# A change to a kernel

A Trainium2 kernel in raw Bass. Each change is traced through the code before it is run; then its result is given, and at the end why.

## The inputs

From the reference program:

~~~python
D_MODEL = 1024
BATCH = 1
SEQ = 256
DEPTH = 2
GRID_W = 64
CTX_LEN = 256
RMS_EPS = 1e-6
ROPE_BASE = 10000.0
FNET_GROUPS = 4
FNET_GROUP_DIM = 64
FNET_WIDTH = FNET_GROUPS * FNET_GROUP_DIM
NA_HEADS = 12
NA_HEAD_DIM = 64
NA_WIDTH = NA_HEADS * NA_HEAD_DIM
NA_KH = 8
NA_KW = 16
NA_KEYW = 2 * NA_KW
NA_NCB = GRID_W // NA_KW
AB_IN = FNET_WIDTH + 3 * NA_WIDTH
AB_OUT = FNET_WIDTH + NA_WIDTH
RET_HEADS = 4
RET_DK = D_MODEL // RET_HEADS
RET_DV = 2 * RET_DK
RET_QK = RET_HEADS * RET_DK
RET_V = RET_HEADS * RET_DV
RET_IN = 2 * RET_QK + 2 * RET_V
RET_CHUNK = 128
N_EXPERTS = 16
N_GROUPS = 4
EXPERTS_PER_GROUP = N_EXPERTS // N_GROUPS
TOP_K = 2
D_EXPERT = D_MODEL // 2
DEPTH_2 = 1
EPS = 1e-6
ATTN_GROUPS = ((128, 1), (512, 4), (2048, 16))
N_GROUPS_2 = 3
HEADS_PER_GROUP = 8
HEAD_DIM = 64
ATTN_WIDTH = HEADS_PER_GROUP * HEAD_DIM
N_ATTN_HEADS = N_GROUPS_2 * HEADS_PER_GROUP
ATTN_QKV_COLS = N_GROUPS_2 * 3 * ATTN_WIDTH
NUM_BUCKETS = 32
REL_MAX_DISTANCE = 1024
def setup_inputs(seed=0):
    out = dict(first_inputs(seed))
    for name, value in second_inputs(seed + 1).items():
        if name != "x":
            out[name + "_2"] = value
    return out
def setup_inputs(seed=0):
    import zlib
    import numpy as np
    out = dict(_drawn_inputs(seed))
    spreads = {}
    factors = {'na_rpb': 8.0,
     'norm_w_2': 3.946,
     'q_norm_w_2': 8.0,
     'k_norm_w_2': 8.0,
     'rel_bias_2': 3.478,
     'lb_fwd_2': 3.077,
     'lb_bwd_2': 3.207,
     'hg_norm_w_2': 8.0}
    for name, (base, spread) in spreads.items():
        noise = np.random.default_rng([zlib.crc32(name.encode()), seed]).standard_normal(out[name].shape)
        drawn = base * np.exp(spread * noise) if base else spread * noise
        out[name] = jnp.asarray(drawn.astype(out[name].dtype))
    for name, factor in factors.items():
        out[name] = (out[name] * factor).astype(out[name].dtype)
    return out
~~~

## The kernel

This version passes the check below. Parts that the changes do not touch are left out, as marked.

~~~python
from contextlib import ExitStack
import numpy as np
import concourse.bass as bass
from concourse import mybir
F32 = mybir.dt.float32
BF16 = mybir.dt.bfloat16
F32R = mybir.dt.float32r
I32 = mybir.dt.int32
U32 = mybir.dt.uint32
ALU = mybir.AluOpType
ACT = mybir.ActivationFunctionType
AX = mybir.AxisListType
P = 128
D = 1024
KT = D // P
SEQ = 256
T = 2 * SEQ
CTX, LAT = slice(0, SEQ), slice(SEQ, T)
SLOTS = 3
BLK = 4096
# ... lines 21 to 30 left out
EXPERTS = 16
AT_H = 8
# ... lines 33 to 35 left out
HG = 8
CH = 32
# ... lines 38 to 43 left out
B_MIXO = B_ADA1 + 4
# ... lines 45 to 49 left out
B_RETO = B_ADA4 + 8
B_MOE1 = B_RETO + 4
B_IB = B_MOE1 + 48
# ... lines 53 to 61 stand in the diff
    for name, n in parts:
        out[name] = slice(at, at + n)
        at += n
    return out, at
# ... lines 66 to 135 left out
def build(nc, w_all, h0, smalls, rpb, cst_d, ca_d, cb_d, cc_d, sel_d, toep_d, xtok_d, y_d, out_d):
    ctx = ExitStack()
    with ctx:
        def sb(name, cols):
            return ctx.enter_context(nc.sbuf_tensor(name, [P, cols], F32))
        def sem(name):
            return ctx.enter_context(nc.semaphore(name))
        ps = ctx.enter_context(nc.psum_tensor("ps", [P, 8, 512], F32))
# ... lines 144 to 150 stand in the diff
        XT_lo = ctx.enter_context(nc.sbuf_tensor("XT_lo", [P, KT * T], F32R))[:, :].rearrange("p (k t) -> p k t", k=KT)
        cst = sb("cst", CST_N)
        sm = sb("sm", SM_N)
        c2s = sb("c2s", 2 * KT + 32)
        modc = sb("modc", 2 * 96)[:, :].rearrange("p (l m s) -> p l m s", l=2, s=2)
        gains = sb("gains", 4 * 2 * KT)[:, :].rearrange("p (n m s) -> p n m s", n=4, s=2)
        inv_rms = sb("inv_rms", T)
        tiny = sb("tiny", 64)
        eps_col = tiny[:, 32:33]
        tick = ctx.enter_context(nc.sbuf_tensor("tick", [P, 32], mybir.dt.bfloat16))
        with nc.sbuf_tensor("arena", [P, 30400], F32) as arena:
            pass
        with nc.sbuf_tensor("arena_r", [P, 30400], F32R) as arena_r:
            pass
        lower = ctx.enter_context(nc.sbuf_tensor("lower", [P, 16064], F32))
        w_hi, w_lo = (ctx.enter_context(nc.sbuf_tensor(n, [P, BLK], F32R))[:, :].rearrange("p (q c) -> p q c", q=4)
                      for n in ("w_hi", "w_lo"))
        x_hi, x_lo = (ctx.enter_context(nc.sbuf_tensor(n, [P, 2 * D], F32R))[:, :].rearrange("p (b k s) -> p b k s", b=2, k=KT)
                      for n in ("x_hi", "x_lo"))
        last_part = sb("last_part", 30400 - 16064 - 2 * BLK - 2 * 2 * D)
        def area(at, cols):
            assert at + cols <= 30400
            return arena[:, at:at + cols]
        def area_r(at, cols):
            assert at + cols <= 30400
            return arena_r[:, at:at + cols]
# ... lines 177 to 180 left out
        def as_f32(rounded):
            return rounded.bitcast(F32)
# ... lines 183 to 221 left out
        gR = area(14336, 4096).rearrange("p (m t) -> p m t", m=16)
# ... lines 223 to 236 left out
        q_b, g_b, zgA, zgB = z1[:, 2], z1[:, 3], z1[:, 4], z1[:, 5]
# ... lines 238 to 256 left out
        z2 = area(14336, 7168).rearrange("p (m t) -> p m t", m=28)
# ... lines 258 to 273 left out
        w_full = [sem(f"w_full{j}") for j in range(SLOTS)]
        w_free = [sem(f"w_free{j}") for j in range(SLOTS)]
        c2_ready, mod_ready, tick_ready = sem("c2_ready"), sem("mod_ready"), sem("tick_ready")
        nm_sq, nm_ms, nm_std, nm_tmp, nm_x = map(sem, ("nm_sq", "nm_ms", "nm_std", "nm_tmp", "nm_x"))
        nm_lo, dw_hi, dw_lo, dw_used = map(sem, ("nm_lo", "dw_hi", "dw_lo", "dw_used"))
        res_done = sem("res_done")
        dve_step = sem("dve_step")
        mx_mm, mx_ev = sem("mx_mm"), sem("mx_ev")
        fn_mm, fn_ev = sem("fn_mm"), sem("fn_ev")
        bias_ready = sem("bias_ready")
        sx_s, sx_neg, sx_e, sx_p, sx_t, sx_c, sx_o, sx_ev = map(sem, (
            "sx_s", "sx_neg", "sx_e", "sx_p", "sx_t", "sx_c", "sx_o", "sx_ev"))
        MIX_UNITS = 22
        rt_mm, rt_sig, gate_ready, gT_mm, gT_ev, gb_mm, gb_ev = map(sem, (
            "rt_mm", "rt_sig", "gate_ready", "gT_mm", "gT_ev", "gb_mm", "gb_ev"))
        up1, up3, silu_rdy, gated_rdy, hid_rdy, dn_mm, dn_free = map(sem, (
            "up1", "up3", "silu_rdy", "gated_rdy", "hid_rdy", "dn_mm", "dn_free"))
        xt_mm, xt_ev, x_st, sel_rdy, pos_mm, full_rdy, slots_rdy, ix_mm, ix_rdy = map(sem, (
            "xt_mm", "xt_ev", "x_st", "sel_rdy", "pos_mm", "full_rdy", "slots_rdy", "ix_mm", "ix_rdy"))
        f_x, f_xa, f_xd, f_u1, f_u3, f_s, f_h, f_ht, f_he, f_d, f_ya, f_hh, f_cmb, f_cT = map(sem, (
            "f_x", "f_xa", "f_xd", "f_u1", "f_u3", "f_s", "f_h", "f_ht", "f_he", "f_d", "f_ya", "f_hh", "f_cmb", "f_cT"))
        f_c = sem("f_c")
        hi_rdy, lo_rdy, split_used, mr_mm, mr_ev, mt_mm, mt_ev = map(sem, (
            "hi_rdy", "lo_rdy", "split_used", "mr_mm", "mr_ev", "mt_mm", "mt_ev"))
        xg_ld, y_st = ([[sem(f"{n}{i}{j}") for j in range(2)] for i in range(2)] for n in ("xg_ld", "y_st"))
        c_ld = [sem(f"c_ld{i}") for i in range(2)]
# ... lines 300 to 306 stand in the diff
            "lv_rdy", "gs_mm", "pt_rdy", "ho_mm", "ho_ev", "go_rdy", "hn_mm", "hn_std", "hb_mm", "hg_done"))
        lb_e, lb_s, tz_mm, tz_rdy, tz_st = map(sem, ("lb_e", "lb_s", "tz_mm", "tz_rdy", "tz_st"))
        z2_mm, z2_ev, v2_mm, v2_ev = map(sem, ("z2_mm", "z2_ev", "v2_mm", "v2_ev"))
        qn_mm, qn_std, qn_rcp, qn_bc, qn_done = map(sem, ("qn_mm", "qn_std", "qn_rcp", "qn_bc", "qn_done"))
        ya_mm, ya_ev, yb_mm, yb_ev, yo_mm, yo_ev, out_done = map(sem, (
            "ya_mm", "ya_ev", "yb_mm", "yb_ev", "yo_mm", "yo_ev", "out_done"))
# ... lines 313 to 320 stand in the diff
        AT_PAIRS = [(hp, q) for hp in range(AT_H // 2) for q in range(2)]
        AT0 = len(NA_PAIRS)
        def na_q(seg, q):
            return slice(seg * SEQ + q * P, seg * SEQ + (q + 1) * P)
        def half(h):
            return slice(HD * (h % 2), HD * (h % 2) + HD)
        def part_of(n, q, turned, of):
            s = of[:, (n % SLOTS) * BLK:(n % SLOTS + 1) * BLK]
            if turned:
                return s[:, q * 1024:(q + 1) * 1024].rearrange("p (k m) -> p k m", k=2)
            return s.rearrange("p (k m) -> p k m", k=KT)[:, :, q * P:(q + 1) * P]
        def mix_hi(p):
            return mix_w[p % 5].rearrange("p (k m) -> p k m", k=4 if 14 <= p < 16 else 2 if p >= 16 else KT)
        def mix_part(p, of):
            n = B_MIX + p // 4
            if 14 <= p < 16:
                s = of[:, (n % SLOTS) * BLK:(n % SLOTS + 1) * BLK].rearrange("p (k m) -> p k m", k=KT)
                return s[:, 4 * (p - 14):4 * (p - 14) + 4, SEQ:2 * SEQ]
            return part_of(n, p % 4, p >= 16, of)
        def mix_free(p):
# ... lines 341 to 346 stand in the diff
            return buf.rearrange("p (k m) -> p k m", k=2 if p // 4 in RET_V else KT)
        def ret_free(p):
            if p < 4 or p == 32:
                return None
            if p in (33, 34):
                return rp_mm, 32
# ... lines 353 to 358 left out
        def z_piece(p):
            if p < 8:
                return B_IB + p // 4, p % 4, True, area_r((18432 if p < 4 else 14336) + 1024 * (p % 4), 1024)
            if p < 56:
                at = 8192 + 1024 * (p % 4)
                if p >= 40 and p % 4 < 2 or p >= 48:
                    at = 24576 + 1024 * (p % 2)
# ... lines 366 to 400 left out
        def _(sp):
            sp.dma_start(sm[:, :], smalls).then_inc(ld_sm, 16)
            for j in range(SLOTS):
                sp.dma_start(slot(j), w_all[j]).then_inc(w_full[j], 16)
                if j == 0:
                    sp.dma_start(cst[:, :], cst_d).then_inc(ld_cst, 16)
                    sp.dma_start(hT, h0).then_inc(ld_h, 16)
            with sp.Fori(1, N_BLK // SLOTS) as i:
                for j in range(SLOTS):
                    sp.wait_ge(w_free[j], i)
                    sp.dma_start(slot(j), w_all[i * SLOTS + j]).then_inc(w_full[j], 16)
# ... lines 412 to 420 stand in the diff
                nt = 4 if layer == 0 else 2
                pool.wait_ge(ix_rdy, 2 * layer + 1)
                pool.wait_ge(x_st, 64 if layer == 0 else 96)
# ... lines 424 to 440 left out
            for layer in range(2):
                pool.wait_ge(res_done, 2 * layer + 1)
                by_load(pool, layer, gather, ungather)
                pool.wait_ge(res_done, 2 * layer + 2)
# ... lines 445 to 459 left out
        def _(pe):
            def arrive(n):
                pe.wait_ge(w_full[n % SLOTS], 16 * (n // SLOTS + 1))
            def chain(out, pairs):
                for i, (a, b) in enumerate(pairs):
                    last = nc.tensor.matmul(out, a, b, start=(i == 0), stop=(i == len(pairs) - 1))
                return last
            def release(n):
                nc.tensor.matmul(ps[0:32, 7, 0:2], tick[:, 0:32], tick[:, 0:2], start=True, stop=True).then_inc(
                    w_free[n % SLOTS], 1)
# ... lines 470 to 486 left out
            def mod_cols_of(a, bank, after=1):
# ... lines 488 to 490 left out
                at = 8 * (after - 1)
# ... lines 492 to 497 left out
            def three_terms(out, a_hi, a_lo, b_hi, b_lo, first, final):
                for i, (a, b) in enumerate(((a_hi, b_hi), (a_lo, b_hi), (a_hi, b_lo))):
                    last = nc.tensor.matmul(out, a, b, start=(first and i == 0), stop=(final and i == 2))
                return last
# ... lines 502 to 666 left out
            def experts(layer):
# ... lines 668 to 677 left out
                w2 = w[2].rearrange("p (k m) -> p k m", k=4)
# ... lines 679 to 709 left out
            for b in range(5):
                for m in range((4, 4, 4, 2, 0)[b]):
# ... lines 712 to 714 left out
                    w, w2 = mix_hi(unit), mix_part(unit, ring_r)
# ... lines 716 to 754 left out
            for i in range(len(NA_PAIRS) + 3):
                if i < len(NA_PAIRS):
                    seg, hp, q = NA_PAIRS[i]
# ... lines 758 to 767 left out
                    last.then_inc(sx_s, 1)
                if 0 <= i - 2 < len(NA_PAIRS):
# ... lines 770 to 772 left out
                    if u:
                        pe.wait_ge(sx_c, u)
# ... lines 775 to 779 left out
                    last.then_inc(sx_t, 1)
                if i >= 3:
                    u = i - 3
                    seg, hp, q = NA_PAIRS[u]
                    n = 4 if seg else 2
                    pe.wait_ge(sx_c, u + 1)
                    if u >= 2:
                        pe.wait_ge(sx_ev, u - 1)
                    for kt in range(n):
                        for e in range(2):
                            h = 2 * hp + e
                            last = nc.tensor.matmul(ps[half(e), 6 + u % 2, 0:P], Vt[:, kt, h * HD:(h + 1) * HD],
# ... lines 792 to 806 stand in the diff
            mod_rows_of(9, 5)
            mod_cols_of(8, 6)
            mod_cols_of(9, 6)
# ... lines 810 to 821 left out
            for b in range(12):
                n = B_RET + b
                for m in range(4):
                    if unit >= 4:
                        pe.wait_ge(rp_ev, unit - 3)
# ... lines 827 to 837 left out
                    else:
                        pe.wait_ge(dw_lo, DW_RET + unit + 1)
                        w, w2 = ret_hi(unit), part_of(n, m, False, ring_r)
# ... lines 841 to 861 left out
            for h in range(RET_H):
# ... lines 863 to 876 left out
                chain(ps[:, 4, 0:SEQ], [(ones, sqR[:, m]) for m in range(4)]).then_inc(rn_mm, 1)
# ... lines 878 to 881 left out
            for b in range(4):
                arrive(B_RETO + b)
                w = slot(B_RETO + b, "p (k m) -> p k m", k=16)
# ... lines 885 to 892 stand in the diff
            by_load(pe, 1, routed, dense)
            norm(4)
            norm(5)
            def z_tile(p, out, between=None):
                w, w2 = z_hi(p), z_part(p, ring_r)
                for k in range(KT):
                    last = three_terms(out, w[:, k], w2[:, k], z_x[:, k], XT_lo[:, k, LAT], k == 0, k == KT - 1)
# ... lines 900 to 904 left out
            for b in range(2):
                for tt in range(2):
                    for k in range(KT):
                        if b == 0 and tt == 0:
                            pe.wait_ge(nm_lo, LO_Z + k + 1)
                        if tt == 0 and k % 2 == 0:
                            pe.wait_ge(dw_lo, DW_Z + 4 * b + k // 2 + 1)
# ... lines 912 to 1001 left out
            for b in range(10):
                for hf in range(2):
# ... lines 1004 to 1006 left out
                    if b < 7:
                        for m in range(2):
                            if 1 <= 2 * u + m <= 4:
                                gla_spread(2 * u + m - 1)
                            elif 2 * u + m == 5:
                                pe.wait_ge(hg_done, 4)
                            pe.wait_ge(dw_lo, DW_Z + 56 + 2 * u + m + 1)
                            last = z_tile(56 + 2 * u + m, ps[:, u % 6, m * SEQ:(m + 1) * SEQ])
                        last.then_inc(z2_mm, 1)
                        if u >= 3:
                            sum_heads(u - 3)
                    else:
                        if u == 14:
                            sum_heads(11)
                        for k in range(KT):
# ... lines 1022 to 1024 left out
                            if hf == 0 and k % 2 == 0:
                                pe.wait_ge(dw_lo, DW_Z + 56 + p + 1)
                            last = z_rows(56 + p, k, hf, ps[:, u % 6, :])
                            if hf == 1 and k % 2 == 1 and k < KT - 1:
                                last.then_inc(dw_used, 1)
                        last.then_inc(z2_mm, 1)
# ... lines 1031 to 1036 stand in the diff
                    if i:
                        pe.wait_ge(sx_neg, AT0 + i)
                    for g in range(AT_G):
                        for e in range(2):
                            last = nc.tensor.matmul(ps[:, 2 * e + g // 2, (g % 2) * SEQ:(g % 2 + 1) * SEQ],
                                                    z2[half(e), 4 + 8 * g + hp, q * P:(q + 1) * P],
                                                    z2[half(e), 8 + 8 * g + hp, :], start=True, stop=True)
                    last.then_inc(sx_s, 1)
                if i >= 3:
                    u = i - 3
                    hp, q = AT_PAIRS[u]
                    pe.wait_ge(sx_c, AT0 + u + 1)
                    if u:
                        pe.wait_ge(sx_ev, AT0 + u)
# ... lines 1051 to 1057 left out
                    last.then_inc(sx_o, 1)
                if 0 <= i - 2 < len(AT_PAIRS):
                    u = i - 2
                    pe.wait_ge(sx_p, AT0 + u + 1)
                    for t in range(12):
# ... lines 1063 to 1095 stand in the diff
                a, b = NORM_COLS[i]
                if i == 0:
                    act.wait_ge(ld_h, 16)
                elif i < 5:
                    act.wait_ge(res_done, i)
                else:
                    act.wait_ge(nm_tmp, NORM_AT[5])
                for k in range(KT):
                    nc.scalar.activation(XT[:, k, a:b], hT[:, k, a:b], ACT.Square).then_inc(nm_sq, 1)
                act.wait_ge(nm_ms, i + 1)
                nc.scalar.activation(inv_rms[:, 0:b - a], ps[:, 7, 0:b - a], ACT.Sqrt, bias=eps_col, scale=1.0 / D).then_inc(nm_std, 1)
# ... lines 1107 to 1236 left out
            for u in range(22):
                act.wait_ge(mx_mm, u + 1)
# ... lines 1239 to 1252 left out
            for n, (seg, f) in enumerate((s, f) for s in range(2) for f in range(2)):
                act.wait_ge(fn_mm, 2 * n + 1)
                nc.scalar.activation(acs[:, 0], ps[:, 4, :].rearrange("p (t c) -> p t c", t=2), ACT.Copy).then_inc(fn_ev, 1)
# ... lines 1256 to 1261 stand in the diff
                    n2 = 2 * T if NA_PAIRS[u][0] else 2 * SEQ
                    act.wait_ge(sx_t, u + 1)
                    if u >= 2:
                        act.wait_ge(sx_o, u - 1)
                    nc.scalar.activation(probsT0[:, u % 2, 0:n2], ps[:, 4:6, :].rearrange("p b k -> p (b k)")[:, 0:n2],
                                         ACT.Copy).then_inc(sx_c, 1)
                if i < len(NA_PAIRS):
                    nk = T if NA_PAIRS[i][0] else SEQ
                    act.wait_ge(sx_neg, i + 1)
                    if i >= 2:
                        act.wait_ge(sx_t, i - 1)
                    for e in range(2):
                        last = nc.scalar.activation(probs0[:, i % 2, e, 0:nk], ps[:, 2 * (i % 2) + e, 0:nk], ACT.Exp,
# ... lines 1275 to 1280 stand in the diff
            norm_out(1)
            router(0)
            by_load(act, 0, routed, dense)
# ... lines 1284 to 1290 left out
            def ret_split(p):
                n = B_RET + p // 4
                if p % 4 == 0:
                    act.wait_ge(w_full[n % SLOTS], 16 * (n // SLOTS + 1))
                if ret_free(p):
                    act.wait_ge(*ret_free(p))
                nc.scalar.activation(ret_hi(p), part_of(n, p % 4, p // 4 in RET_V, ring), ACT.Copy).then_inc(dw_hi, 1)
# ... lines 1298 to 1345 left out
            def z_split(p):
                n, q, turned, buf = z_piece(p)
                if q == 0:
                    act.wait_ge(w_full[n % SLOTS], 16 * (n // SLOTS + 1))
                if z_free(p):
                    act.wait_ge(*z_free(p))
                nc.scalar.activation(z_hi(p), z_part(p, ring), ACT.Copy).then_inc(dw_hi, 1)
# ... lines 1353 to 1389 left out
            act.wait_ge(hn_mm, HG)
            nc.scalar.activation(r8, ps[0:HG, 6, 0:SEQ], ACT.Sqrt, bias=eps_col[0:HG], scale=1.0 / P).then_inc(hn_std, 1)
            for p in range(59, 61):
                z_split(p)
            for u in range(20):
                act.wait_ge(z2_mm, u + 1)
                src = ps[:, u % 6, :]
                if u < 2:
                    nc.scalar.activation(z2[:, 2 * u:2 * u + 2], src.rearrange("p (m t) -> p m t", m=2), ACT.Silu).then_inc(z2_ev, 1)
                elif u < 14:
                    nc.scalar.activation(z2[:, 2 * u:2 * u + 2], src.rearrange("p (m t) -> p m t", m=2), ACT.Copy)
                    if u >= 4:
                        act.wait_ge(qn_mm, u - 3)
                    nc.scalar.activation(sq2[:, u % 2], src, ACT.Square).then_inc(z2_ev, 1)
                else:
# ... lines 1405 to 1410 stand in the diff
                            z_split(p)
# ... lines 1412 to 1417 stand in the diff
                    if i >= 4:
                        act.wait_ge(sx_o, AT0 + i - 3)
                    nc.scalar.activation(probsT2, ps[:, 4:7, :].rearrange("p b k -> p (b k)"), ACT.Copy).then_inc(sx_c, 1)
                if i < len(AT_PAIRS):
                    act.wait_ge(sx_neg, AT0 + i + 1)
                    for e in range(2):
                        p2 = probs2[i % 3][:, e]
# ... lines 1425 to 1433 stand in the diff
            def link(ins):
                steps[0] += 1
                ins.then_inc(dve_step, 1)
                dve.wait_ge(dve_step, steps[0])
            def mods_out(a, bank, at=0):
                dve.wait_ge(mt_mm, 12 if a == 10 else a + 1)
                layer, m = a // 12, 4 * (a % 12)
                nc.vector.tensor_tensor(modc[:, layer, m:m + 4], ps[:, bank, at:at + 8].rearrange("p (m s) -> p m s", s=2),
                                        sm[:, SM["ada_b"]][:, 48 * layer + m:48 * layer + m + 4].unsqueeze(2).broadcast_to([P, 4, 2]),
                                        ALU.add).then_inc(mt_ev, 1)
# ... lines 1444 to 1515 left out
            def routed(layer):
# ... lines 1517 to 1524 left out
                at, val, top = rt2[:, 0:n16], rt2[:, 64:64 + n16], rt2[:, 128:128 + n16]
# ... lines 1526 to 1669 left out
            def mix_split(p):
                dve.wait_ge(dw_hi, p + 1)
                nc.vector.tensor_tensor(mix_part(p, ring_r), mix_part(p, ring), as_f32(mix_hi(p)), ALU.subtract).then_inc(dw_lo, 1)
            mix_split(0)
            dve.wait_ge(mod_ready, 1)
            for k in range(KT):
# ... lines 1676 to 1681 left out
                nc.vector.tensor_tensor(XT_lo[:, k], XT[:, k], as_f32(mix_x[:, k]), ALU.subtract).then_inc(nm_lo, 1)
# ... lines 1683 to 1686 left out
            for q in range(2):
# ... lines 1688 to 1690 left out
                bias_rdy = nc.vector.tensor_tensor(b, b, ca[:, CA["shut"]].unsqueeze(1).broadcast_to(shape), ALU.add)
                for p in (range(12, 16), range(16, 20))[q]:
                    mix_split(p)
# ... lines 1694 to 1699 stand in the diff
                    dve.wait_ge(sx_s, i + 1)
                    nc.vector.tensor_reduce(stat[:, 8 * i:8 * i + 2], ps[:, 2 * (i % 2):2 * (i % 2) + 2, 0:nk], AX.X, ALU.max,
                                            negate=True).then_inc(sx_neg, 1)
                if 0 <= i - 1 < len(NA_PAIRS):
                    u = i - 1
                    nk = T if NA_PAIRS[u][0] else SEQ
# ... lines 1706 to 1710 left out
                    last.then_inc(sx_p, 1)
                if i >= 3:
                    u = i - 3
# ... lines 1714 to 1720 stand in the diff
                    last = nc.vector.scalar_tensor_tensor(part, ps[:, m % 4, seg * SEQ:(seg + 1) * SEQ],
                                                          modc[:, 0, 16 + m, seg:seg + 1], part, ALU.mult, ALU.add)
                last.then_inc(mx_ev if m < 7 else res_done, 1)
# ... lines 1724 to 1726 left out
            def norm_lo(i, k, seg, n, hi):
# ... lines 1728 to 1731 left out
                nc.vector.tensor_tensor(XT_lo[:, k, seg * SEQ:(seg + 1) * SEQ], part, as_f32(hi[:, k]), ALU.subtract).then_inc(nm_lo, 1)
            def ret_split(p):
                n = B_RET + p // 4
                dve.wait_ge(dw_hi, DW_RET + p + 1)
                nc.vector.tensor_tensor(part_of(n, p % 4, p // 4 in RET_V, ring_r), part_of(n, p % 4, p // 4 in RET_V, ring),
                                        as_f32(ret_hi(p)), ALU.subtract).then_inc(dw_lo, 1)
# ... lines 1738 to 1742 left out
            for k in range(KT):
                nc.vector.tensor_tensor(XT[:, k, CTX], hT[:, k, CTX], inv_rms[:, CTX], ALU.mult).then_inc(nm_tmp, 1)
# ... lines 1745 to 1780 left out
            for h in range(RET_H):
                if h == 0:
                    dve.wait_ge(rp_mm, 48)
# ... lines 1784 to 1799 left out
                g = gR[:, 4 * h:4 * h + 4]
                link(nc.vector.tensor_tensor(g, g, irR.unsqueeze(1).broadcast_to([P, 4, SEQ]), ALU.mult))
                nc.vector.tensor_tensor(g, g, oR, ALU.mult).then_inc(rn_rdy, 1)
                for a in range(max(16, 15 + 2 * h), 17 + 2 * h):
# ... lines 1804 to 1812 stand in the diff
            def z_split(*ps_):
                for p in ps_:
                    dve.wait_ge(dw_hi, DW_Z + p + 1)
                    nc.vector.tensor_tensor(z_part(p, ring_r), z_part(p, ring), as_f32(z_hi(p)), ALU.subtract).then_inc(dw_lo, 1)
            norm(4)
            dve.wait_ge(nm_tmp, NORM_AT[5])
            z_split(*range(4))
            norm(5)
            for k in range(KT):
                dve.wait_ge(nm_x, NORM_AT[4] + k + 1)
                nc.vector.tensor_tensor(XT_lo[:, k, LAT], XT[:, k, LAT], as_f32(z_x[:, k]), ALU.subtract).then_inc(nm_lo, 1)
            z_split(*range(4, 12))
            def gla_decay(d):
                dve.wait_ge(z1_ev, 4 * (d + 1))
                for h in range(HG):
                    at = 8 * d + h
# ... lines 1829 to 1866 left out
            def gla_levels(d):
# ... lines 1868 to 1873 left out
                for n, x, first in ((L2K, bc, 2 * d), (L2Q, lf, 2 - 2 * d)):
                    of = x[:, d].rearrange("p h (j c t) -> p (h j) c t", j=2, t=CH)[:, :, first:first + 2]
# ... lines 1876 to 1912 left out
            for h in range(HG):
# ... lines 1914 to 1925 left out
                nc.vector.tensor_tensor(diag, diag, mrg.rearrange("p (k x) -> p k x", k=2), ALU.add).then_inc(pt_rdy, 1)
# ... lines 1927 to 1933 left out
            for i in range(HG // 2):
                dve.wait_ge(hb_mm, i + 1)
                g2 = g_b[:, 2 * i:2 * i + 2]
                nc.vector.tensor_tensor(g2, g2, ps[:, 6, :].rearrange("p (e t) -> p e t", e=2), ALU.mult).then_inc(hg_done, 1)
# ... lines 1938 to 1944 stand in the diff
                dve.wait_ge(qn_bc, v + 1)
                w = (tiny[:, 40:43] if v % 4 < 2 else sm[:, SM["kn"]])[:, v // 4:v // 4 + 1]
                z = z2[:, 4 + 2 * v:6 + 2 * v]
# ... lines 1948 to 1953 stand in the diff
                    dve.wait_ge(ld_bias2[i % 4], 32 * (i // 4 + 1))
                    if i >= 3:
                        dve.wait_ge(sx_t, AT0 + i - 2)
# ... lines 1957 to 1960 left out
                    last.then_inc(sx_neg, 1)
                if 0 <= i - 1 < len(AT_PAIRS):
                    u = i - 1
                    dve.wait_ge(sx_e, AT0 + u + 1)
# ... lines 1965 to 1969 left out
                if i >= 3:
                    u = i - 3
                    hp, q = AT_PAIRS[u]
# ... lines 1973 to 1986 stand in the diff
def columns_of(v):
    return np.ascontiguousarray(v.reshape(-1, P).T)
def weight_blocks(w, rows, cols):
    k, m = w.shape
    b = w.reshape(k // rows, rows // P, P, m // cols, cols)
    return b.transpose(0, 3, 2, 1, 4).reshape(-1, P, rows // P * cols)
def kernel(**inputs):
# ... lines 1994 to 1998 left out
    blocks = [ada[0], weight_blocks(a["mixab_w_in"][0], D, 512), ada[1], weight_blocks(a["mixab_w_out"][0], D, 512), ada[2]]
    def expert_blocks(layer):
        w1 = a["moe_w1"][layer].reshape(EXPERTS, KT, P, 512).transpose(0, 2, 1, 3).reshape(EXPERTS, P, BLK)
        w3 = a["moe_w3"][layer].reshape(EXPERTS, KT, P, 2, 256).transpose(0, 2, 3, 1, 4).reshape(EXPERTS, P, BLK)
        w2 = a["moe_w2"][layer].reshape(EXPERTS, 4, P, D).transpose(0, 2, 1, 3).reshape(EXPERTS, P, BLK)
# ... lines 2004 to 2007 left out
    qk = rw[:, :2048].reshape(D, 8, 2, 2, 64).transpose(0, 1, 3, 2, 4).reshape(D, 2048)
    blocks.append(weight_blocks(qk, D, 512))
    blocks.append(weight_blocks(rw[:, 2048:], D, 512))
    blocks.append(ada[4])
    blocks.append(weight_blocks(a["ret_w_out"][0], 2048, 256))
    blocks.append(expert_blocks(1))
# ... lines 2014 to 2021 stand in the diff
    rows = lambda v: np.broadcast_to(v.reshape(1, -1), (P, v.size))
    c2 = np.stack([columns_of(a["c_ctx"]), columns_of(a["c"][0])], -1).reshape(P, 2 * KT)
    rel = np.zeros((P, 24), a["rel_bias_2"].dtype)
# ... lines 2025 to 2037 left out
    args = {k: nc.dram_tensor(k, v.shape, F32, kind="ExternalInput").ap() for k, v in arrays.items()}
    args["toep_d"] = nc.dram_tensor("toep_d", (24, 512), F32, kind="Internal").ap()
    args["xtok_d"] = nc.dram_tensor("xtok_d", (T, D), F32, kind="Internal").ap()
    args["y_d"] = nc.dram_tensor("y_d", (EXPERTS * P, D), F32, kind="Internal").ap()
    args["out_d"] = nc.dram_tensor("out_d", (P, KT, SEQ), F32, kind="ExternalOutput").ap()
# ... lines 2043 to 2045 left out
~~~

## The check

Each version is built for the chip and then run in the instruction-level simulator with its race detector on. The run must end, and the outputs must be finite and agree with the reference within bounds. A version can fail by a data race, a semaphore race, a deadlock, NaN or inf, wrong values, a read of memory that it has not written, or a refusal by the build. The simulator fills memory that was never written with NaN and refuses most reads of bytes that still belong to an earlier tile. The race detector takes semaphore waits and drains, with what follows from them, as order. Queue order serves between TensorE's matmuls and transposes, except in the row-tile case below; on another engine it does not order a compute instruction's write after an earlier compute instruction's read, whatever the distance. It also counts as data races, when nothing orders them, two engines on one PSUM bank and 32-partition quadrant, reads included; two matmuls from different row tiles of one tiling mode into one bank and quadrant; and two Pool instructions in which different Q7 cores both read or both write the same 16 partitions, the cores being counted from each operand's start partition. A wait on an engine's compute instruction covers its earlier compute instructions. Most reads of SBUF or PSUM bytes last written under another tensor's name are refused, padding included.

## Change 1, to the kernel above

~~~diff
--- before.py
+++ after.py
@@ -53,9 +53,9 @@
 B_Z1 = B_IB + 2
 B_Z2 = B_Z1 + 12
 B_V2 = B_Z2 + 7
-B_PA = B_V2 + 3
-B_PB = B_PA + 1
-B_WO = B_PB + 2
+B_PB = B_V2 + 3
+B_PA = B_PB + 2
+B_WO = B_PA + 1
 N_BLK = B_WO + 2
 def columns(*parts):
     at, out = 0, {}
@@ -144,7 +144,10 @@
         with nc.sbuf_tensor("ring", [P, SLOTS * BLK], F32) as ring:
             pass
         ring_r = ctx.enter_context(nc.sbuf_tensor("ring_r", [P, SLOTS * BLK], F32R))
-        hT = sb("hT", KT * T)[:, :].rearrange("p (k t) -> p k t", k=KT)
+        with nc.sbuf_tensor("hT", [P, KT * T], F32) as hT_:
+            pass
+        hT = hT_[:, :].rearrange("p (k t) -> p k t", k=KT)
+        hT_r = ctx.enter_context(nc.sbuf_tensor("hT_r", [P, KT * T], F32R))[:, :].rearrange("p (k t) -> p k t", k=KT)
         with nc.sbuf_tensor("XT", [P, KT * T], F32) as XT_:
             pass
         XT = XT_[:, :].rearrange("p (k t) -> p k t", k=KT)
@@ -300,7 +303,7 @@
         rp_mm, rp_ev, rope_done, lg_ready, dk_arg, dk_exp, dk_rdy, rs_mm, rs_rdy, ro_mm, ro_ev, rn_mm, rn_std, rn_rdy = \
             map(sem, ("rp_mm", "rp_ev", "rope_done", "lg_ready", "dk_arg", "dk_exp", "dk_rdy", "rs_mm", "rs_rdy",
                       "ro_mm", "ro_ev", "rn_mm", "rn_std", "rn_rdy"))
-        y_mm, y_ev = sem("y_mm"), sem("y_ev")
+        xo_hi = sem("xo_hi")
         z1_mm, z1_ev, ib_mm, ib_ev = map(sem, ("z1_mm", "z1_ev", "ib_mm", "ib_ev"))
         f_rdy, lf_rdy, b_rdy, e_rdy = map(sem, ("f_rdy", "lf_rdy", "b_rdy", "e_rdy"))
         lv_rdy, gs_mm, pt_rdy, ho_mm, ho_ev, go_rdy, hn_mm, hn_std, hb_mm, hg_done = map(sem, (
@@ -313,8 +316,8 @@
         def slot(n, pattern=None, **kw):
             s = ring[:, (n % SLOTS) * BLK:(n % SLOTS + 1) * BLK]
             return s.rearrange(pattern, **kw) if pattern else s
-        DW_RET, DW_Z = 20, 20 + 48
-        LO_RET, LO_Z = KT, KT + 2 * KT
+        DW_MO, DW_RET, DW_Z, DW_LAST = 20, 28, 76, 76 + 96
+        LO_MO, LO_RET, LO_Z, LO_G, LO_AT, LO_ZG = 8, 16, 32, 40, 48, 52
         NORM_AT = [0, KT, 2 * KT, 4 * KT, 5 * KT, 6 * KT, 7 * KT]
         NORM_COLS = [(0, T), (0, T), (0, T), (SEQ, T), (SEQ, T), (SEQ, T)]
         NA_PAIRS = [(seg, hp, q) for seg in (1, 0) for hp in range(NA_H // 2) for q in range(2)]
@@ -341,6 +344,40 @@
             if p < 5:
                 return None
             return mx_mm, {19: 18}.get(p, p - 4)
+        mo_x = area_r(7168, 4096).rearrange("p (k t) -> p k t", k=KT)
+        mo_w = [area_r(at, 1024).rearrange("p (k m) -> p k m", k=KT) for at in (13312, 14336, 15360, 11264, 12288)]
+        def mixo_free(p):
+            if p < 3:
+                return None
+            return (sx_s, len(NA_PAIRS) // 2) if p < 5 else (mx_mm, MIX_UNITS + p - 4)
+        g_hi, g_lo = hT_r[:, :, CTX], hT_r[:, :, LAT]
+        at_hi, at_lo = XT_lo[:, 0:4, CTX], XT_lo[:, 4:KT, CTX]
+        zg_hi, zg_lo = hT_r[:, :, CTX], hT_r[:, :, LAT]
+        def last_hi(p):
+            if p < 8 and p % 6 < 2:
+                return XT_lo[:, :, SEQ + p % 6 * P:SEQ + p % 6 * P + P]
+            at = 1024 * (p % 4 - 2) if p in (2, 3) else 1024 * (p - 2) if p < 6 else 1024 * (p % 4)
+            if 12 <= p < 16:
+                at = (12288, 26112, 27648, 4608)[p - 12]
+            return area_r(at, 1024).rearrange("p (k m) -> p k m", k=4 if 8 <= p < 12 else KT)
+        def last_part(p, of):
+            if p < 8:
+                return part_of(B_PB + p // 4, p % 4, False, of)
+            if p >= 12:
+                return part_of(B_WO + (p - 12) // 4, p % 4, False, of)
+            s = of[:, (B_PA % SLOTS) * BLK:(B_PA % SLOTS + 1) * BLK].rearrange("p (k m) -> p k m", k=4)
+            return s[:, :, (p - 8) * SEQ:(p - 7) * SEQ]
+        def last_free(p):
+            n = len(AT_PAIRS)
+            if p < 2:
+                return z2_mm, 20
+            if p < 6:
+                return sx_neg, AT0 + n
+            if p < 12:
+                return yb_mm, p - 5
+            if p < 16:
+                return (sx_o, AT0 + n) if p == 15 else (sx_t, AT0 + n)
+            return ya_mm, 2 * (p - 15)
         RET_V = range(4, 8)
         def ret_hi(p):
             buf = ret_w[p % 4 if p < 32 else 4 + (p - 32) % 3]
@@ -412,9 +449,10 @@
             for n in range(N_BLK - (N_BLK - SLOTS) % SLOTS, N_BLK):
                 sp.wait_ge(w_free[n % SLOTS], n // SLOTS)
                 sp.dma_start(slot(n), w_all[n]).then_inc(w_full[n % SLOTS], 16)
-            sp.wait_ge(yo_ev, KT)
-            sp.dma_start(out_d, XT[:, :, LAT]).then_inc(out_done, 16)
-            sp.wait_ge(out_done, 16)
+            for a, b in ((0, 4), (4, 7), (7, KT)):
+                sp.wait_ge(yo_ev, b)
+                sp.dma_start(out_d[:, a:b], XT[:, a:b, LAT]).then_inc(out_done, 16)
+            sp.wait_ge(out_done, 48)
         @block.gpsimd
         def _(pool):
             def gather(layer):
@@ -792,15 +830,20 @@
                                                     probsT0[:, u % 2, (e * n + kt) * P:(e * n + kt + 1) * P],
                                                     start=(kt == 0), stop=(kt == n - 1))
                     last.then_inc(sx_o, 1)
-            pe.wait_ge(sx_ev, len(NA_PAIRS))
             for b in range(2):
-                arrive(B_MIXO + b)
-                w = slot(B_MIXO + b, "p (k m) -> p k m", k=KT)
                 for m in range(4):
                     u = 4 * b + m
                     if u >= 4:
                         pe.wait_ge(mx_ev, MIX_UNITS + u - 3)
-                    chain(ps[:, u % 4, :], [(w[:, k, m * P:(m + 1) * P], XT[:, k]) for k in range(KT)]).then_inc(mx_mm, 1)
+                    pe.wait_ge(dw_lo, DW_MO + u + 1)
+                    w, w2 = mo_w[u % 5], part_of(B_MIXO + b, m, False, ring_r)
+                    for k in range(KT):
+                        if u == 0:
+                            pe.wait_ge(nm_lo, LO_MO + k + 1)
+                        last = three_terms(ps[:, u % 4, :], w[:, k], w2[:, k], mo_x[:, k], XT_lo[:, k], k == 0, k == KT - 1)
+                    last.then_inc(mx_mm, 1)
+                if b == 0:
+                    pe.wait_ge(sx_ev, len(NA_PAIRS))
                 release(B_MIXO + b)
             norm(1)
             mod_rows_of(8, 4)
@@ -885,8 +928,8 @@
                 for m in range(2):
                     u = 2 * b + m
                     if u >= 4:
-                        pe.wait_ge(y_ev, u - 3)
-                    chain(ps[:, u % 4, 0:SEQ], [(w[:, k, m * P:(m + 1) * P], gR[:, k]) for k in range(16)]).then_inc(y_mm, 1)
+                        pe.wait_ge(rp_ev, 48 + u - 3)
+                    chain(ps[:, u % 4, 0:SEQ], [(w[:, k, m * P:(m + 1) * P], gR[:, k]) for k in range(16)]).then_inc(rp_mm, 1)
                 release(B_RETO + b)
             norm(3)
             router(1)
@@ -1031,6 +1074,23 @@
                 release(B_Z2 + b)
             pe.wait_ge(qn_done, 12)
             pe.wait_ge(z2_ev, 20)
+            def last_tile(p, out, x_hi, x_lo, first_x=None, tile=slice(0, P)):
+                w, w2 = last_hi(p), last_part(p, ring_r)
+                pe.wait_ge(dw_lo, DW_LAST + p + 1)
+                n = 4 if 8 <= p < 12 else KT
+                for k in range(n):
+                    if first_x is not None:
+                        pe.wait_ge(nm_lo, first_x + k + 1)
+                    last = three_terms(out, w[:, k, tile], w2[:, k, tile], x_hi[:, k], x_lo[:, k], k == 0, k == n - 1)
+                return last
+            def gated_tile(m):
+                if m >= 4:
+                    pe.wait_ge(yb_ev, m - 3)
+                if m == 0:
+                    pe.wait_ge(sx_neg, AT0 + len(AT_PAIRS))
+                last_tile(m, ps[:, m % 4, 0:SEQ], g_hi, g_lo, LO_G if m == 0 else None).then_inc(yb_mm, 1)
+                if m % 4 == 3:
+                    release(B_PB + m // 4)
             for i in range(len(AT_PAIRS) + 3):
                 if i < len(AT_PAIRS):
                     hp, q = AT_PAIRS[i]
@@ -1063,33 +1123,21 @@
                         last = nc.tensor.transpose(ps[:, 4 + t // 4, t % 4 * P:(t % 4 + 1) * P],
                                                    probs2[u % 3][:, t // 6, t % 6 * P:(t % 6 + 1) * P], ident)
                     last.then_inc(sx_t, 1)
+                if i >= len(AT_PAIRS):
+                    gated_tile(i - len(AT_PAIRS))
             pe.wait_ge(sx_ev, AT0 + len(AT_PAIRS))
-            arrive(B_PA)
-            w = slot(B_PA, "p (k m) -> p k m", k=4)
+            for m in range(3, 8):
+                gated_tile(m)
+            pe.wait_ge(sx_c, AT0 + len(AT_PAIRS))
             for m in range(8):
-                if m >= 4:
-                    pe.wait_ge(ya_ev, m - 3)
-                chain(ps[:, m % 4, 0:SEQ], [(w[:, k, m * P:(m + 1) * P], z2[:, k]) for k in range(4)]).then_inc(ya_mm, 1)
+                if m >= 3:
+                    pe.wait_ge(ya_ev, m - 2)
+                last_tile(8 + m // 2, ps[:, 4 + m % 3, 0:SEQ], at_hi, at_lo, LO_AT if m == 0 else None,
+                          slice(m % 2 * P, m % 2 * P + P)).then_inc(ya_mm, 1)
             release(B_PA)
             for m in range(8):
-                if m % 4 == 0:
-                    arrive(B_PB + m // 4)
-                    w = slot(B_PB + m // 4, "p (k m) -> p k m", k=KT)
-                if m >= 2:
-                    pe.wait_ge(yb_ev, m - 1)
-                chain(ps[:, 4 + m % 2, 0:SEQ],
-                      [(w[:, k, (m % 4) * P:(m % 4 + 1) * P], g_b[:, k]) for k in range(KT)]).then_inc(yb_mm, 1)
-                if m % 4 == 3:
-                    release(B_PB + m // 4)
-            pe.wait_ge(yb_ev, KT)
-            for m in range(8):
-                if m % 4 == 0:
-                    arrive(B_WO + m // 4)
-                    w = slot(B_WO + m // 4, "p (k m) -> p k m", k=KT)
-                if m >= 4:
-                    pe.wait_ge(yo_ev, m - 3)
-                chain(ps[:, m % 4, 0:SEQ],
-                      [(w[:, k, (m % 4) * P:(m % 4 + 1) * P], zgA[:, k]) for k in range(KT)]).then_inc(yo_mm, 1)
+                pe.wait_ge(*((yo_ev, m - 3) if m >= 4 else (yb_ev, KT)))
+                last_tile(12 + m, ps[:, m % 4, 0:SEQ], zg_hi, zg_lo, LO_ZG if m == 0 else None).then_inc(yo_mm, 1)
         @block.scalar
         def _(act):
             def norm_in(i):
@@ -1256,6 +1304,20 @@
                 rows_out(4 + n, 6 + n % 2)
                 act.wait_ge(fn_mm, 2 * n + 2)
                 nc.scalar.activation(XT[:, f, seg * SEQ:(seg + 1) * SEQ], ps[:, 5, 0:SEQ], ACT.Copy).then_inc(fn_ev, 1)
+            def mixo_split(p):
+                n = B_MIXO + p // 4
+                if p % 4 == 0:
+                    act.wait_ge(w_full[n % SLOTS], 16 * (n // SLOTS + 1))
+                if mixo_free(p):
+                    act.wait_ge(*mixo_free(p))
+                nc.scalar.activation(mo_w[p % 5], part_of(n, p % 4, False, ring), ACT.Copy).then_inc(dw_hi, 1)
+            def mixo_x(k):
+                if k < 2:
+                    act.wait_ge(fn_ev, 8)
+                    act.wait_ge(sx_s, len(NA_PAIRS) // 2)
+                else:
+                    act.wait_ge(sx_ev, len(NA_PAIRS) // 2 + 2 * (k - 1))
+                nc.scalar.activation(mo_x[:, k], XT[:, k], ACT.Copy).then_inc(xo_hi, 1)
             for i in range(len(NA_PAIRS) + 2):
                 if 0 <= i - 2 < len(NA_PAIRS):
                     u = i - 2
@@ -1275,6 +1337,15 @@
                                                     bias=stat[:, 8 * i + e:8 * i + e + 1],
                                                     accum_out=stat[:, 8 * i + 2 + e:8 * i + 3 + e])
                     last.then_inc(sx_e, 1)
+                if i in (12, 14, 16, 18, 20):
+                    mixo_split(i // 2 - 6)
+                if i in (13, 15):
+                    mixo_x((i - 13) // 2)
+                if i >= 17 and i % 2:
+                    mixo_x((i - 13) // 2)
+            mixo_x(7)
+            for p in range(5, 8):
+                mixo_split(p)
             norm_in(1)
             rows_out(8, 4)
             rows_out(9, 5)
@@ -1405,6 +1476,9 @@
                     nc.scalar.activation(v2[:, (u - 14) // 2, u % 2], src, ACT.Copy).then_inc(z2_ev, 1)
                 for p in (range(61 + 2 * u, 63 + 2 * u) if u < 14 else range(0)):
                     z_split(p)
+                if 4 <= u < 12:
+                    act.wait_ge(hg_done, HG // 2)
+                    nc.scalar.activation(g_hi[:, u - 4], g_b[:, u - 4], ACT.Copy).then_inc(xo_hi, 1)
                 if u in (14, 16):
                     for p in range(89 + 4 * ((u - 14) // 2), 93 + 4 * ((u - 14) // 2)):
                         if p < 96:
@@ -1412,6 +1486,17 @@
                 if u == 13:
                     act.wait_ge(qn_mm, 12)
                     nc.scalar.activation(rr2, ps[0:48, 6, 0:SEQ], ACT.Sqrt, bias=eps_col[0:48], scale=1.0 / HD).then_inc(qn_std, 1)
+            def last_split(p):
+                n = B_PB + p // 4 if p < 8 else B_PA if p < 12 else B_WO + (p - 12) // 4
+                if p % 4 == 0:
+                    act.wait_ge(w_full[n % SLOTS], 16 * (n // SLOTS + 1))
+                act.wait_ge(*last_free(p))
+                nc.scalar.activation(last_hi(p), last_part(p, ring), ACT.Copy).then_inc(dw_hi, 1)
+            def attended_hi(hp):
+                act.wait_ge(sx_ev, AT0 + 2 * hp + 2)
+                nc.scalar.activation(at_hi[:, hp], z2[:, hp], ACT.Copy).then_inc(xo_hi, 1)
+            last_split(0)
+            last_split(1)
             for i in range(len(AT_PAIRS) + 2):
                 if i >= 3:
                     act.wait_ge(sx_t, AT0 + i - 2)
@@ -1425,9 +1510,23 @@
                         last = nc.scalar.activation(p2, p2, ACT.Exp, scale=-1.0, bias=stat2[:, 8 * i + e:8 * i + e + 1],
                                                     accum_out=stat2[:, 8 * i + 2 + e:8 * i + 3 + e])
                     last.then_inc(sx_e, 1)
+                if i in (5, 7, 9):
+                    attended_hi((i - 5) // 2)
+                if i >= len(AT_PAIRS):
+                    last_split(i - len(AT_PAIRS) + 2)
             act.wait_ge(sx_t, AT0 + len(AT_PAIRS))
             act.wait_ge(sx_o, AT0 + len(AT_PAIRS) - 1)
             nc.scalar.activation(probsT2, ps[:, 4:7, :].rearrange("p b k -> p (b k)"), ACT.Copy).then_inc(sx_c, 1)
+            last_split(4)
+            last_split(5)
+            attended_hi(3)
+            for p in range(6, 16):
+                last_split(p)
+            for m in range(8):
+                act.wait_ge(yb_ev, KT + m + 1)
+                nc.scalar.activation(zg_hi[:, m], zgA[:, m], ACT.Copy).then_inc(xo_hi, 1)
+                if m % 2:
+                    last_split(16 + m // 2)
         @block.vector
         def _(dve):
             steps = [0]
@@ -1694,6 +1793,14 @@
             bias_rdy.then_inc(bias_ready, 1)
             for a in range(4, 8):
                 mods_out(a, 3)
+            def mixo_split(p):
+                n = B_MIXO + p // 4
+                dve.wait_ge(dw_hi, DW_MO + p + 1)
+                nc.vector.tensor_tensor(part_of(n, p % 4, False, ring_r), part_of(n, p % 4, False, ring), as_f32(mo_w[p % 5]),
+                                        ALU.subtract).then_inc(dw_lo, 1)
+            def mixo_x(k):
+                dve.wait_ge(xo_hi, k + 1)
+                nc.vector.tensor_tensor(XT_lo[:, k], XT[:, k], as_f32(mo_x[:, k]), ALU.subtract).then_inc(nm_lo, 1)
             for i in range(len(NA_PAIRS) + 3):
                 if i < len(NA_PAIRS):
                     nk = T if NA_PAIRS[i][0] else SEQ
@@ -1714,7 +1821,14 @@
                     seg, hp, q = NA_PAIRS[u]
                     dve.wait_ge(sx_o, u + 1)
                     nc.vector.tensor_copy(XT[:, 2 + hp, na_q(seg, q)], ps[:, 6 + u % 2, 0:P]).then_inc(sx_ev, 1)
+                if i in (13, 15, 17, 19, 21):
+                    mixo_split((i - 13) // 2)
+                if i in (14, 16) or i >= 18 and i % 2 == 0:
+                    mixo_x((i - 14) // 2)
+            mixo_x(7)
             for m in range(8):
+                if m < 3:
+                    mixo_split(5 + m)
                 dve.wait_ge(mx_mm, MIX_UNITS + m + 1)
                 for seg in range(2):
                     part = hT[:, m, seg * SEQ:(seg + 1) * SEQ]
@@ -1804,9 +1918,9 @@
                     mods_out(a, 6)
             mods_out(23, 6)
             for m in range(8):
-                dve.wait_ge(y_mm, m + 1)
+                dve.wait_ge(rp_mm, 48 + m + 1)
                 nc.vector.scalar_tensor_tensor(hT[:, m, LAT], ps[:, m % 4, 0:SEQ], modc[:, 1, 16 + m, 1:2], hT[:, m, LAT],
-                                               ALU.mult, ALU.add).then_inc(y_ev if m < 7 else res_done, 1)
+                                               ALU.mult, ALU.add).then_inc(rp_ev if m < 7 else res_done, 1)
             norm(3)
             router(1)
             by_load(dve, 1, routed, dense)
@@ -1938,7 +2052,12 @@
                 if i in (1, 2):
                     z_split(58 + i)
             link(nc.vector.tensor_scalar(tiny[:, 40:43], sm[:, SM["qn"]], -0.125, None, ALU.mult))
-            z_split(*range(61, 89))
+            for p in range(61, 89):
+                z_split(p)
+                if 69 < p < 86 and p % 2 == 0:
+                    k = (p - 70) // 2
+                    dve.wait_ge(xo_hi, KT + k + 1)
+                    nc.vector.tensor_tensor(g_lo[:, k], g_b[:, k], as_f32(g_hi[:, k]), ALU.subtract).then_inc(nm_lo, 1)
             dve.wait_ge(qn_std, 1)
             nc.vector.reciprocal(rr2, rr2).then_inc(qn_rcp, 1)
             for v in range(12):
@@ -1948,6 +2067,17 @@
                 nc.vector.scalar_tensor_tensor(z, z, w, ps[:, 6, :].rearrange("p (m t) -> p m t", m=2),
                                                ALU.mult, ALU.mult).then_inc(qn_done, 1)
                 z_split(*{0: (89,), 1: (90,), 2: (91, 92), 6: (93,), 7: (94,), 8: (95,)}.get(v, ()))
+            def last_split(p):
+                dve.wait_ge(dw_hi, DW_LAST + p + 1)
+                nc.vector.tensor_tensor(last_part(p, ring_r), last_part(p, ring), as_f32(last_hi(p)), ALU.subtract).then_inc(dw_lo, 1)
+            def attended_lo(hp):
+                dve.wait_ge(xo_hi, 2 * KT + hp + 1)
+                nc.vector.tensor_tensor(at_lo[:, hp], z2[:, hp], as_f32(at_hi[:, hp]), ALU.subtract).then_inc(nm_lo, 1)
+            def gated_out(m):
+                dve.wait_ge(yb_mm, m + 1)
+                nc.vector.tensor_tensor(zgB[:, m], zgB[:, m], ps[:, m % 4, 0:SEQ], ALU.mult).then_inc(yb_ev, 1)
+            last_split(0)
+            last_split(1)
             for i in range(len(AT_PAIRS) + 3):
                 if i < len(AT_PAIRS):
                     dve.wait_ge(sx_s, AT0 + i + 1)
@@ -1973,14 +2103,33 @@
                     dve.wait_ge(sx_o, AT0 + u + 1)
                     part = z2[:, hp, q * P:(q + 1) * P]
                     nc.vector.tensor_tensor(part, part, ps[:, 7, 0:P], ALU.mult).then_inc(sx_ev, 1)
+                if i in (6, 8, 10):
+                    attended_lo((i - 6) // 2)
+                if 8 <= i < 10:
+                    last_split(i - 6)
+            last_split(4)
+            last_split(5)
+            attended_lo(3)
+            for m in range(8):
+                gated_out(m)
+                if m < 6:
+                    last_split(6 + m)
+            for p in range(12, 16):
+                last_split(p)
+            def summed_lo(m):
+                dve.wait_ge(xo_hi, 2 * KT + 4 + m + 1)
+                nc.vector.tensor_tensor(zg_lo[:, m], zgA[:, m], as_f32(zg_hi[:, m]), ALU.subtract).then_inc(nm_lo, 1)
             for m in range(8):
                 dve.wait_ge(ya_mm, m + 1)
-                nc.vector.tensor_tensor(zgA[:, m], zgA[:, m], ps[:, m % 4, 0:SEQ], ALU.mult).then_inc(ya_ev, 1)
-            dve.wait_ge(ya_ev, KT)
-            for m in range(8):
-                dve.wait_ge(yb_mm, m + 1)
-                link(nc.vector.tensor_tensor(zgB[:, m], zgB[:, m], ps[:, 4 + m % 2, 0:SEQ], ALU.mult))
+                nc.vector.tensor_tensor(zgA[:, m], zgA[:, m], ps[:, 4 + m % 3, 0:SEQ], ALU.mult).then_inc(ya_ev, 1)
+                if m:
+                    summed_lo(m - 1)
+                dve.wait_ge(ya_ev, m + 1)
                 nc.vector.tensor_tensor(zgA[:, m], zgA[:, m], zgB[:, m], ALU.add).then_inc(yb_ev, 1)
+                if m % 2 and m > 1:
+                    last_split(16 + m // 2 - 1)
+            summed_lo(KT - 1)
+            last_split(19)
             for m in range(8):
                 dve.wait_ge(yo_mm, m + 1)
                 nc.vector.tensor_tensor(XT[:, m, LAT], hT[:, m, LAT], ps[:, m % 4, 0:SEQ], ALU.add).then_inc(yo_ev, 1)
@@ -2014,8 +2163,8 @@
     w2 = weight_blocks(a["w_in_2"][0], D, 512)
     order = [16, 17, 12, 13, 14, 15, 10, 11, 18, 19, 20, 21, 22, 23, 9, 0, 1, 3, 4, 6, 7, 2, 5, 8]
     blocks.append(w2[order])
+    blocks.append(weight_blocks(a["w_proj_b_2"][0], D, 512))
     blocks.append(weight_blocks(a["w_proj_a_2"][0], 512, D))
-    blocks.append(weight_blocks(a["w_proj_b_2"][0], D, 512))
     blocks.append(weight_blocks(a["w_out_2"][0], D, 512))
     w_all = np.concatenate(blocks)
     h0 = np.concatenate([a["ctx"][0], a["x"][0]]).T.reshape(KT, P, T).transpose(1, 0, 2)
~~~

### Trace

1. Hunks in order.
 - The block order becomes V2, PB (2 blocks), PA (1), WO (2), and `kernel` appends its blocks to match.
 - `hT` becomes an F32 view whose bytes are allocated again as `hT_r` in F32R.
 - `y_mm`/`y_ev` go; `xo_hi` is added.
 - The constants DW_* (20, 28, 76, 172) and LO_* (8, 16, 32, 40, 48, 52) are set.
 - New buffers: `mo_x`, `mo_w`, `g_hi/g_lo`, `at_hi/at_lo`, `zg_hi/zg_lo`, `last_hi`.
 - SP stores the output in three pieces.
 - PE: mix-out, PB, PA and WO become three-term products; RETO uses `rp_mm`/`rp_ev`.
 - ACT and DVE gain the matching splits and copies.

2. Blocks. B_PB = B_V2+3, B_PA = B_PB+2, B_WO = B_PA+1, total unchanged. The appended order is PB, PA, WO. WO's two blocks take the slots of the PB blocks three places earlier, which `release(B_PB + m // 4)` frees. Consistent.

3. Mix-out counts. There are 24 NA pairs, so `sx_s` is awaited at 12. `dw_lo` before it is 20 (mix pieces 0..19), and `nm_lo` is 8 from the mix input. PE unit 0 waits `dw_lo` 21 and `nm_lo` 9..16.
 - ACT issues split 0 at i=12 and DVE takes it at i=13. ACT issues x0 at i=13 and DVE takes it at i=14.
 - x2 waits `sx_ev` 14, the pairs seg 0, hp 0. DVE gives that at its i=16 and ACT asks at its i=17; DVE uses `xo_hi` 3 at i=18. No cycle.
 - Last: x7 waits `sx_ev` 24, and DVE takes it after its loop, when `sx_ev` 24 was already issued.
 - Splits 5..7 wait `mx_mm` 23..25, which units 0..2 give; DVE handles them at m=0..2 before waiting on `mx_mm`. For m=0, split 5 needs unit 0, already possible. This closes.

4. Does mix-out write PSUM banks 0..3 too early, now that `sx_ev` is awaited later? The scores are read by DVE's reduce and ACT's Exp. PE has passed `sx_c` 24 before issuing the last PV product, and ACT issues that copy after the last Exp. Bank 7 is written by `release`, which follows `pe.wait_ge(sx_ev, len(NA_PAIRS))`. Ordered. Whether every arena range of `mo_x` (7168..11264) and `mo_w` (11264..16384) is dead by then rests on left-out lines.

5. RETO: `rp_mm` ends at 48, and units give 49..56; DVE waits `48 + m + 1`. PE at u=4 waits `rp_ev` 49, which DVE's m=0 gives, provided `rp_ev` is 48 beforehand. PE's printed loop uses `rp_ev, unit - 3` with 48 units. This closes as far as the lines are printed.

6. Last stage counts. `xo_hi`: 8 from mix-out, 8 for g, 4 for attended, 8 for summed; DVE waits KT+k+1, 16+hp+1 and 20+m+1, agreeing. `nm_lo`: 8+8+16+8 = 40 = LO_G, then 48 = LO_AT, 52 = LO_ZG.
 - `dw_lo`: 76+96 = 172 = DW_LAST. Twenty further pieces are split by both engines in order: 0, 1, 2, 3, 4, 5, then 6..11, 12..15, 16..19.
 - DVE's 16..18 come at m=3, 5, 7 and 19 at the end; ACT's come at m=1, 3, 5, 7. Piece 16 waits `ya_mm` 2, piece 19 `ya_mm` 8.

7. Can the gated tiles hang? PE i=8 issues tile 0 after `sx_neg` AT0+8, with pieces 0 and 1 split before the loop. Tile 2 at i=10 needs piece 2: ACT i=8, DVE i=8. Piece 6 waits `yb_mm` 1, which tile 0 gives. Tile 4 waits `yb_ev` 1, from `gated_out(0)` after pieces 4, 5 and `attended_lo(3)`; that last needs `sx_ev` AT0+8, given at DVE's i=10. No cycle. PA uses banks 4..6 after `sx_c` AT0+8, and m=3 waits `ya_ev` 1. Ordered.

8. The name `last_part` is rebound from a tensor to a function; the tensor's allocation is already entered in the stack. Harmless.

9. Who writes and reads the bytes of `hT_r`? `g_hi, g_lo = hT_r[:, :, CTX], hT_r[:, :, LAT]`, and `zg_hi, zg_lo` are the same. The context half of `hT` has no printed reader after the second layer. The latent half is different. Is it still wanted after z?
 - DVE, around pieces 70..84, runs `nc.vector.tensor_tensor(g_lo[:, k], g_b[:, k], as_f32(g_hi[:, k]), ALU.subtract)` for k = 0..7. That covers all 8×256 latent columns of the residual.
 - Later `summed_lo(m)` writes `zg_lo[:, m]`, the same columns, for m = 0..7.
 - The last loop is unchanged: `nc.vector.tensor_tensor(XT[:, m, LAT], hT[:, m, LAT], ps[:, m % 4, 0:SEQ], ALU.add)`.

10. Can these be different bytes? `hT_` is entered by a `with` that ends at once, and `hT_r` of equal size follows in the same place, exactly the idiom of `ring`/`ring_r` and `arena`/`arena_r`. `hT[:, m, LAT]` and `hT_r[:, m, LAT]` use the same k and t layout. For m=0 the read covers columns 256..511, last written by `summed_lo(0)`. No printed line between `summed_lo` and the final add puts the residual back, and the block from `summed_lo` to the end is fully printed.

11. What results? The final read goes through the name `hT` to bytes last written as `hT_r`; the check refuses such a read. `as_f32` is a bitcast of the same handle and keeps the name, but the final line does not use it. Were the read allowed, the output would add a tiny low part instead of the residual x, so the values would be wrong as well.

12. Does a race come before? The `g_lo` writes follow norm(5)'s ACT Squares of `hT`, through `nm_ms`, `nm_x` and z, far earlier. The `zg_hi` writes wait `yb_ev` KT+m+1, after all gated tiles have read `g_hi`. `zg_lo` follows `ya_mm`, which PE issues after the gated tiles. The output store waits `yo_ev`. Nothing printed races.

13. Weighing: counts, slots and bank orders hold. The one certain fault, on every schedule, is that the residual in `hT[:, :, LAT]` is overwritten under `hT_r` and then read as `hT` at the first trip of the last DVE loop. The forecast is a refused read of bytes that belong to another tensor's data; wrong values would stand behind it.

Verdict before the run: it reads memory that it has not written, or goes out of bounds (chance of passing: 5 in 100).

### Result

The version read memory that it had not written, or went out of bounds.

~~~text
RuntimeError: Attempt to read data for sbuf tensor hT (id: 8) accessed memory that's potentially conflicting with
  - hT_r (line 150, 
~~~

## Trying a fix

Steps 9 to 11 found it: the message's `hT` (id: 8) is the residual the final add reads, and `hT_r` (line 150) holds `g_lo` and `zg_lo`. The message is cut there. Both low parts need other bytes; in place over `g_b` and `zgA`, likely 6144 and 8192, costs none.

~~~diff
--- before.py
+++ after.py
@@ -351,7 +351,7 @@
                 return None
             return (sx_s, len(NA_PAIRS) // 2) if p < 5 else (mx_mm, MIX_UNITS + p - 4)
-        g_hi, g_lo = hT_r[:, :, CTX], hT_r[:, :, LAT]
+        g_hi, g_lo = hT_r[:, :, CTX], area_r(6144, 2048).rearrange("p (k t) -> p k t", k=KT)
         at_hi, at_lo = XT_lo[:, 0:4, CTX], XT_lo[:, 4:KT, CTX]
-        zg_hi, zg_lo = hT_r[:, :, CTX], hT_r[:, :, LAT]
+        zg_hi, zg_lo = hT_r[:, :, CTX], area_r(8192, 2048).rearrange("p (k t) -> p k t", k=KT)
         def last_hi(p):
             if p < 8 and p % 6 < 2:
~~~

The latent half of `hT` is then never written as `hT_r`, and every wait stays. Each subtraction follows the `xo_hi` of the copy that read its source, and PE reads the result after `nm_lo`. The addresses are the main risk: `z1` is left out, but `z_piece` leaving 8192 at piece 40 and 10240 at piece 48 fits `z1` starting at 0 with groups of 2048. A wrong address would race or spoil values; left-out readers could hide a second fault. Chance of passing: 80 in 100.

The patched version was refused by the build.

~~~text
DOES NOT COMPILE: (TensorTensor: I-14051)Source Kernel "kernel:"File "kernel.py",line 2060 [INTERNAL_ERROR] [NCC_IBIR228] State buffer allocation failed: total size of tensors that need to be allocated in state buffer to execute I-14051 exceeds state buffer per-partition capacity.
Total accessed bytes per partition: 259592
Tensor details:
arena: 121600 Bytes per Partition and total of: 15564800 Bytes in SB
hT_r: 16384 Bytes per Partition and total of: 2097152 Bytes in SB
arena_r: 121600 Bytes per Partition and total of: 15564800 Bytes in SB
SB partition size: 229376
[cut]
~~~

### A second try, on top of the first

The first cause was not disproved; the patch fell short, because the build refused it before the simulator ran. The refused instruction, I-14051 at line 2060, is the `g_lo` subtraction: it names `arena` through `g_b`, `hT_r` through `g_hi` and `arena_r` through `g_lo`. The build adds whole tensors per instruction, aliases included: 121600 + 16384 + 121600 = 259584 bytes of the stated 259592, over 229376. `arena` with `arena_r` alone makes 243200, so the `summed_lo` subtraction has the same slip. A repair can give both in-place low parts a smaller F32R tensor over the start of the arena. `low_r` with 10240 columns just reaches the end of the `zgA` range, and brings the sum to 121600 + 16384 + 40960 = 178944. The start of `z1` remains likely, not printed.

~~~diff
--- before.py
+++ after.py
@@ -165,4 +165,6 @@
             pass
         with nc.sbuf_tensor("arena_r", [P, 30400], F32R) as arena_r:
+            pass
+        with nc.sbuf_tensor("low_r", [P, 10240], F32R) as low_r:
             pass
         lower = ctx.enter_context(nc.sbuf_tensor("lower", [P, 16064], F32))
@@ -351,7 +353,7 @@
                 return None
             return (sx_s, len(NA_PAIRS) // 2) if p < 5 else (mx_mm, MIX_UNITS + p - 4)
-        g_hi, g_lo = hT_r[:, :, CTX], area_r(6144, 2048).rearrange("p (k t) -> p k t", k=KT)
+        g_hi, g_lo = hT_r[:, :, CTX], low_r[:, 6144:8192].rearrange("p (k t) -> p k t", k=KT)
         at_hi, at_lo = XT_lo[:, 0:4, CTX], XT_lo[:, 4:KT, CTX]
-        zg_hi, zg_lo = hT_r[:, :, CTX], area_r(8192, 2048).rearrange("p (k t) -> p k t", k=KT)
+        zg_hi, zg_lo = hT_r[:, :, CTX], low_r[:, 8192:10240].rearrange("p (k t) -> p k t", k=KT)
         def last_hi(p):
             if p < 8 and p % 6 < 2:
~~~

`low_r` is opened and closed where `arena_r` was, so it starts at the same byte and takes no further space. Both subtractions now sum to 178944 bytes, and a matmul with `arena_r` weights and a `low_r` operand to 162560. Each low part is written and read only through `low_r`, so no name conflict arises. The inferred start of `z1` is still the main risk, together with any fault that the refused `hT` read and the build refusal hid. Chance of passing: 80 in 100.

The patched version passed the check.

The run confirms that no refused read or build limit remains (not run on a chip). The patch cures the overwritten residual and keeps the three-term products. The pass does not prove the guessed start of `z1`: that the low parts lie exactly over `g_b` and `zgA` still rests on left-out lines.

## Why change 1 failed

The deciding rule comes from the check: most reads of SBUF or PSUM bytes last written under another tensor's name are refused. Before the change no `hT_r` existed, so the latent half survived to the final add. A second rule comes from the build's refusal: the tensors that one instruction names are summed whole, aliases included, and must fit one partition.

A chip would be harmed too, by the code: the add would take low parts of the gated sum in place of the residual (not run).

The trace in hindsight. The trace's forecast was right, and steps 9 to 11 decided it. The recounts in steps 3 and 6 hold: `nm_lo` reaches 8+8+16+8 = 40, `dw_lo` 76+96 = 172, and `xo_hi` stands at 8, 16 and 20 before its later users. The message bears out step 10's inference that `hT` and `hT_r` share bytes.

Steps 4 and 5 left arena lifetimes and `rp_ev` to left-out lines. The patched version keeps those lines and passed.

To carry over. When a change gives an existing buffer a second tensor name to reuse its bytes as scratch, follow the old name to its last reader, here a residual add at the end, separately for each half that is reused. When scratch moves to an alias of a large buffer, add up the whole sizes of the tensors that each instruction then names.
